# A change to a kernel

A Trainium2 kernel in Tile. Each change is traced through the code before it is run; then its result is given, and at the end why.

## The inputs

From the reference program:

~~~python
D_MODEL = 1024
BATCH = 1
SEQ = 1024
DEPTH = 2
PLE_DIM = 256
SB_HEADS = 8
SB_HEAD_DIM = 64
SB_WIDTH = SB_HEADS * SB_HEAD_DIM
RW_HEADS = 8
RW_HEAD_DIM = 64
RW_WIDTH = RW_HEADS * RW_HEAD_DIM
RW_DECAY_LORA = 64
RW_AAA_LORA = 64
RW_GATE_LORA = 160
RW_GN_EPS = 64e-5
RW_IN = 3 * RW_WIDTH + RW_DECAY_LORA + RW_AAA_LORA + RW_GATE_LORA
HYB_IN = 3 * SB_WIDTH + RW_IN
HYB_OUT = SB_WIDTH + RW_WIDTH
MLA_HEADS = 16
MLA_NOPE = 64
MLA_ROPE = 32
MLA_V = 64
MLA_Q_RANK = 384
MLA_KV_RANK = 256
MLA_DOWN = MLA_Q_RANK + MLA_KV_RANK + MLA_ROPE
ROPE_THETA = 10000.0
FFN_DIM = 2816
CONV_WIDTH = 3
Q_BLOCK = 128
NORM_EPS = 1e-6
N_EVEN = (DEPTH + 1) // 2
N_ODD = DEPTH // 2
kernel_name = "hybrid_sb_rwkv7_mla_convglu"
F32 = jnp.float32
~~~

The reference program's inputs, by name, type and shape:

~~~text
x: float32 [1, 1024, 1024]
p: float32 [2, 1, 1024, 256]
positions: int32 [1, 1024]
attn_norm: float32 [2, 1024]
ffn_norm: float32 [2, 1024]
ffn_w_in: float32 [2, 1024, 5632]
ffn_conv_w: float32 [2, 3, 2816]
ffn_conv_b: float32 [2, 2816]
ffn_w_out: float32 [2, 2816, 1024]
ple_w_proj: float32 [2, 256, 1024]
ple_norm: float32 [2, 1024]
ple_gate_norm: float32 [2, 1024]
ple_w_gate: float32 [2, 1024, 1024]
hyb_w_in: float32 [1, 1024, 3360]
hyb_w_out: float32 [1, 1024, 1024]
rw_mu: float32 [1, 1824]
rw_w0: float32 [1, 512]
rw_w2: float32 [1, 64, 512]
rw_a0: float32 [1, 512]
rw_a2: float32 [1, 64, 512]
rw_g2: float32 [1, 160, 512]
rw_k_k: float32 [1, 512]
rw_k_a: float32 [1, 512]
rw_r_k: float32 [1, 8, 64]
rw_ln_w: float32 [1, 512]
rw_ln_b: float32 [1, 512]
mla_w_down: float32 [1, 1024, 672]
mla_q_norm: float32 [1, 384]
mla_kv_norm: float32 [1, 256]
mla_w_uq: float32 [1, 384, 1536]
mla_w_ukv: float32 [1, 256, 2048]
mla_w_o: float32 [1, 1024, 1024]
final_norm: float32 [1024]
~~~

## The kernel

This version passes the check below. Parts that the changes do not touch are left out, as marked.

~~~python
from contextlib import ExitStack
import numpy as np
import concourse.bacc as bacc
import concourse.bass as bass
import concourse.tile as tile
from concourse import mybir
from concourse.bass_utils import run_bass_kernel_spmd
from concourse.masks import make_identity
F32 = mybir.dt.float32
R = mybir.dt.float32r
I32 = mybir.dt.int32
BF = mybir.dt.bfloat16
AF = mybir.ActivationFunctionType
OP = mybir.AluOpType
AX = mybir.AxisListType
PSUM = bass.MemoryType.PSUM
P = 128
S = 1024
D = 1024
KD = D // P
BW = 512
NBLK = S // BW
FFN = 2816
NFT = FFN // P
NORM_EPS = 1e-6
GN_EPS = 64e-5
HEADS = 8
PAIRS = HEADS // 2
CH = 64
NCH = S // CH
LEAD = 1.0
AHEAD = 2
WAIT = 6
SB_COST = PAIRS * KD * (KD + 1) // 2
DECAY_C = float(np.exp(-0.5))
MLA_H = 16
QR = 384
KVR = 256
ROPE_HALF = 16
MLA_SCALE = 1.0 / float(np.sqrt(96.0))
COLS = {}
def _col_layout():
    at = 0
    for name, n in (
        ("attn_norm0", 8), ("attn_norm1", 8), ("ffn_norm0", 8), ("ffn_norm1", 8),
        ("ple_norm0", 8), ("ple_norm1", 8), ("ple_gate_norm0", 8), ("ple_gate_norm1", 8),
        ("final_norm", 8),
        ("conv_b0", NFT), ("conv_b1", NFT),
        ("conv_w00", NFT), ("conv_w01", NFT), ("conv_w02", NFT),
        ("conv_w10", NFT), ("conv_w11", NFT), ("conv_w12", NFT),
        ("mu_r", 4), ("mu_k", 4), ("mu_v", 4), ("mu_l", 1), ("mu_g", 2),
        ("w0", 4), ("a0", 4), ("k_k", 4), ("k_a", 4), ("r_k", 4), ("ln_w", 8), ("ln_b", 4),
        ("q_norm", 3), ("kv_norm", 2), ("inv_freq", 1), ("rope_sign", 1),
    ):
        COLS[name] = (at, n)
        at += n
    return at
NCOLS = _col_layout()
class Trunk:
    def __init__(self, ctx, tc, t):
        self.ctx, self.tc, self.nc, self.t = ctx, tc, tc.nc, t
    def constants(self):
        nc, tc = self.nc, self.tc
        cp = self.ctx.enter_context(tc.tile_pool(name="const", bufs=1))
        self.cols = cp.tile([P, NCOLS], F32, name="cols")
        nc.sync.dma_start(out=self.cols, in_=self.t["cols"])
        self.ident = cp.tile([P, P], F32, name="ident")
        make_identity(nc, self.ident)
        self.ones = cp.tile([P, P], F32, name="ones")
        nc.vector.memset(self.ones, 1.0)
        self.eps = cp.tile([P, 2], F32, name="eps")
        nc.vector.memset(self.eps[:, 0:1], NORM_EPS)
        nc.vector.memset(self.eps[:, 1:2], GN_EPS)
        self.identb = cp.tile([P, P], BF, name="identb")
        nc.vector.tensor_copy(out=self.identb, in_=self.ident)
        self.causal, self.before = [cp.tile([P, P], BF, name=n) for n in ("causal", "before")]
        for m, sign, cmp in ((self.causal, 1, OP.is_ge), (self.before, -1, OP.is_gt)):
            nc.vector.memset(m, 0.0)
            nc.gpsimd.affine_select(out=m, in_=m, pattern=[[sign, P]], base=0, channel_multiplier=-sign, compare_op=cmp, fill=-1e30)
    def col(self, name, i=0):
        at, n = COLS[name]
        return self.cols[:, at + i:at + i + 1]
    def sumsq_step(self, pool, acc, src, first):
        nc = self.nc
        if first:
            nc.scalar.activation(out=acc, in_=src, func=AF.Square)
        else:
            sq = pool.tile([P, BW], F32, name="sq", bufs=2)
            nc.scalar.activation(out=sq, in_=src, func=AF.Square)
            nc.vector.tensor_tensor(out=acc, in0=acc, in1=sq, op=OP.add)
    def rms_from(self, pool, psum, acc, n, out):
        nc = self.nc
        ps = psum.tile([P, BW], F32, name="mm")
        nc.tensor.matmul(ps, lhsT=self.ones, rhs=acc, start=True, stop=True)
        sd = pool.tile([P, BW], F32, name="sd", bufs=1)
        nc.scalar.activation(out=sd, in_=ps, func=AF.Sqrt, scale=1.0 / n, bias=self.eps[:, 0:1])
        nc.vector.reciprocal(out=out, in_=sd)
    def split(self, hi, lo, src, eng=None):
        nc = self.nc
        nc.scalar.copy(out=hi, in_=src)
        (eng or nc.gpsimd).tensor_tensor(out=lo, in0=src, in1=hi, op=OP.subtract)
    def split_scaled(self, hi, lo, src, g):
        nc = self.nc
        nc.scalar.activation(out=hi, in_=src, func=AF.Copy, scale=g)
        nc.vector.scalar_tensor_tensor(out=lo, in0=src, scalar=g, in1=hi, op0=OP.mult, op1=OP.subtract)
    def weights(self, wp, src, kt, m, tag="", rawbufs=None, bufs=None):
        nc = self.nc
        raw = wp.tile([P, kt, m], F32, name="wraw" + tag, bufs=rawbufs or self.wbufs[0])
        nc.sync.dma_start(out=raw, in_=src)
        bufs = bufs or self.wbufs[1]
        hi = wp.tile([P, kt, m], R, name="whi" + tag, bufs=bufs)
        lo = wp.tile([P, kt, m], R, name="wlo" + tag, bufs=bufs)
        self.split(hi, lo, raw)
        return hi, lo
    def mm3(self, ps, terms, first=True, last=True):
        nc = self.nc
        seq = []
        for (wh, wl), (xh, xl) in terms:
            seq += [(wh, xh), (wh, xl), (wl, xh)]
        for i, (w, x) in enumerate(seq):
            nc.tensor.matmul(ps, lhsT=w, rhs=x, start=first and i == 0, stop=last and i == len(seq) - 1)
    def linears(self, wp, pm, xs, jobs, major=False, before=None):
        ws = []
        for src, kt, m, evac in jobs:
            kp = min(kt, 4)
            ws.append([(k, kp, self.weights(wp, src[:, k:k + kp], kp, m)) for k in range(0, kt, kp)])
        blocks = [[b] for b in range(NBLK)] if major or len(jobs) > 1 else [range(NBLK)]
        for bl in blocks:
            got = []
            for (src, kt, m, evac), pieces in zip(jobs, ws):
                ps = {b: pm.tile([P, BW], F32, name="mm") for b in bl}
                for i, (k0, kp, (wh, wl)) in enumerate(pieces):
                    for b in bl:
                        xh, xl = xs[b]
                        self.mm3(ps[b][:m], [((wh[:, k], wl[:, k]), (xh[:, k0 + k], xl[:, k0 + k])) for k in range(kp)],
                                 first=i == 0, last=i == len(pieces) - 1)
                got.append((evac, ps))
            for b in bl:
                if before:
                    before(b)
                for evac, ps in got:
                    evac(b, ps[b])
    def operand(self, pool):
        return [(pool.tile([P, KD, BW], R, name="xh", bufs=NBLK), pool.tile([P, KD, BW], R, name="xl", bufs=NBLK))
                for b in range(NBLK)]
    def norm_split(self, pool, psum, h, xs, gname, row):
        accs, rb = [], []
        for b, (xh, xl) in enumerate(xs):
# ... lines 149 to 151 left out
            acc = row.tile([P, BW], F32, name="row")
# ... lines 153 to 155 left out
        def rms(b):
            rb.append(row.tile([P, BW], F32, name="row"))
            self.rms_from(pool, psum, accs[b], D, rb[b])
        return rb, rms
    def open_tail(self, ctx):
        tc = self.tc
        self.wbufs = 3, 6
        self.xp = ctx.enter_context(tc.tile_pool(name="x", bufs=NBLK))
        self.wp = ctx.enter_context(tc.tile_pool(name="w", bufs=2))
        self.sp = ctx.enter_context(tc.tile_pool(name="s", bufs=2))
        self.row = ctx.enter_context(tc.tile_pool(name="row", bufs=6))
        self.pm = ctx.enter_context(tc.tile_pool(name="mm", bufs=8, space=PSUM))
    def block_tile(self, i, dtype=F32):
        return self.mp.tile([P, BW], dtype, name="mh" if i % 2 == 0 else "ml", bufs=8)
# ... lines 170 to 176 left out
        def job(f):
            def ev(b, ps):
                bs = slice(b * BW, (b + 1) * BW)
                nc.vector.tensor_tensor(out=h[:, f, bs], in0=h[:, f, bs], in1=ps, op=OP.add)
            return t[name][f], KD, P, ev
        self.in_groups(xs, [job(f) for f in range(KD)])
    def in_groups(self, xs, jobs, head=3, tail=3, before=None):
        n = len(jobs)
        cuts = [0, head] + list(range(head + 1, n - tail + 1)) + [n]
        for a, b in zip(cuts, cuts[1:]):
            if a < b:
                self.linears(self.wp, self.pm, xs, jobs[a:b], before=None if a else before)
    def conv_glu(self, h, layer):
# ... lines 190 to 195 left out
        def gate_up(i):
            gt = sp.tile([P, 2 + S], F32, name="gt")
# ... lines 198 to 200 left out
            def gate(b, ps):
                nc.vector.tensor_tensor(out=gt[:, 2 + b * BW:2 + (b + 1) * BW], in0=ps, in1=rb[b], op=OP.mult)
            def up(b, ps):
                o = b * BW
                u = sp.tile([P, BW], F32, name="u")
                nc.vector.tensor_tensor(out=u, in0=ps, in1=rb[b], op=OP.mult)
                c0 = sp.tile([P, BW], F32, name="c0")
# ... lines 208 to 217 left out
        for c in range(NFT // group):
# ... lines 219 to 232 left out
            for b in range(NBLK):
                bs = slice(b * BW, (b + 1) * BW)
                for f in range(KD):
                    ps = pm.tile([P, BW], F32, name="mm")
# ... lines 237 to 239 left out
    def ple(self, h, layer):
        nc, t = self.nc, self.t
        wp, sp, pm = self.wp, self.sp, self.pm
        ph = [sp.tile([P, S], R, name="ph", tag="gt") for k in range(2)]
        pl = [[sp.tile([P, BW], R, name="pl", tag=("u", "c0")[k]) for b in range(NBLK)] for k in range(2)]
        for b in range(NBLK):
            bs = slice(b * BW, (b + 1) * BW)
            for k in range(2):
                praw = wp.tile([P, BW], F32, name="praw", tag="wraw", bufs=self.wbufs[0])
# ... lines 249 to 251 left out
        eacc = [self.row.tile([P, BW], F32, name="row") for b in range(NBLK)]
        for f in range(KD):
            wh, wl = self.weights(wp, t["ple_w_proj"][layer, f], 2, P)
            for b in range(NBLK):
                bs = slice(b * BW, (b + 1) * BW)
                ps = pm.tile([P, BW], F32, name="mm")
# ... lines 258 to 263 left out
        def before(b):
            rms(b)
            eb.append(self.row.tile([P, BW], F32, name="row"))
            self.rms_from(sp, pm, eacc[b], D, eb[b])
        def job(f):
            def ev(b, ps):
                bs = slice(b * BW, (b + 1) * BW)
                g = sp.tile([P, BW], F32, name="g", tag="u")
                nc.vector.tensor_tensor(out=g, in0=ps, in1=rb[b], op=OP.mult)
                nc.scalar.activation(out=g, in_=g, func=AF.Sigmoid)
                nc.vector.scalar_tensor_tensor(out=e[f][b], in0=e[f][b], scalar=self.col(f"ple_norm{layer}", f),
                                               in1=eb[b], op0=OP.mult, op1=OP.mult)
                nc.vector.tensor_tensor(out=g, in0=g, in1=e[f][b], op=OP.mult)
                nc.vector.tensor_tensor(out=h[:, f, bs], in0=h[:, f, bs], in1=g, op=OP.add)
            return t["ple_w_gate"][layer, f], KD, P, ev
        self.in_groups(xs, [job(f) for f in range(KD)], before=before)
    def final(self, h, out):
        nc, sp = self.nc, self.sp
        for b in range(NBLK):
            bs = slice(b * BW, (b + 1) * BW)
            acc = self.row.tile([P, BW], F32, name="row")
            r = self.row.tile([P, BW], F32, name="row")
# ... lines 286 to 293 left out
    def rope_tables(self, sp, cosb, sinb, ssgn):
# ... lines 295 to 304 left out
        half_pi = sp.tile([P, 1], F32, name="half_pi", bufs=1)
        nc.vector.memset(half_pi, float(np.pi / 2))
        for b in range(NBLK):
            bs = slice(b * BW, (b + 1) * BW)
            pos = sp.tile([P, BW], I32, name="pos", tag="u")
            nc.sync.dma_start(out=pos, in_=t["positions"][0:1, bs].to_broadcast((P, BW)))
            ang = sp.tile([P, BW], F32, name="ang", tag="u")
            nc.vector.tensor_copy(out=ang, in_=pos)
            nc.vector.tensor_scalar(out=ang, in0=ang, scalar1=self.col("inv_freq"), scalar2=None, op0=OP.mult)
            k = sp.tile([P, BW], F32, name="turns", tag="c0")
# ... lines 315 to 324 left out
    def mla_front(self, ctx, h, close_h):
        nc, tc, t = self.nc, self.tc, self.t
        wp, sp, pm, row = self.wp, self.sp, self.pm, self.row
        cosb, sinb = [sp.tile([P, S], F32, name=n, tag="gt") for n in ("cosb", "sinb")]
# ... lines 329 to 333 left out
        cp = ctx.enter_context(tc.tile_pool(name="mla_c", bufs=1, side="right"))
        qn = [cp.tile([P, 3, S], R, name=f"qn{i}") for i in range(2)]
        kvn = [cp.tile([P, 2, S], R, name=f"kvn{i}") for i in range(2)]
        krope = cp.tile([P, S], R, name="krope")
        def down(c, accs, f, src):
            def ev(b, ps):
                nc.vector.tensor_tensor(out=c[f][b], in0=ps, in1=rb[b], op=OP.mult)
                self.sumsq_step(sp, accs[b], c[f][b], f == 0)
            return t["mla_w_down"][src], KD, P, ev
        lat = []
        for nt in (3, 2):
            lat.append(([[self.block_tile(b) for b in range(NBLK)] for f in range(nt)],
                        [row.tile([P, BW], F32, name="row") for b in range(NBLK)]))
        def rotated(b, ps):
            bs = slice(b * BW, (b + 1) * BW)
            kr = self.block_tile(b)
            nc.vector.tensor_tensor(out=kr[64:], in0=ps[64:], in1=rb[b][64:], op=OP.mult)
            t1 = sp.tile([P, BW], F32, name="t1", tag="u")
            t2 = sp.tile([P, BW], F32, name="t2", tag="c0")
            nc.vector.tensor_tensor(out=t1[64:96], in0=kr[64:96], in1=cosb[64:96, bs], op=OP.mult)
            nc.vector.tensor_tensor(out=t2[64:96], in0=kr[96:128], in1=ssgn[b][96:128], op=OP.mult)
            nc.vector.tensor_tensor(out=t1[64:96], in0=t1[64:96], in1=t2[64:96], op=OP.add)
            self.split(krope[64:96, bs], krope[96:128, bs], t1[64:96], eng=nc.vector)
# ... lines 357 to 359 left out
        for (c, accs), dst, gname in zip(lat, (qn, kvn), ("q_norm", "kv_norm")):
            nt = len(c)
            for b in range(NBLK):
                bs = slice(b * BW, (b + 1) * BW)
                r = row.tile([P, BW], F32, name="row")
# ... lines 365 to 370 left out
    def mla_rope(self, qn, cosb, sinb):
# ... lines 372 to 374 left out
        for g in range(2):
            ws = [self.weights(wp, t["mla_w_uq"][8 + 2 * g + j], 3, P) for j in range(2)]
            for b in range(NBLK):
                bs = slice(b * BW, (b + 1) * BW)
                pr = []
                for wh, wl in ws:
                    ps = pm.tile([P, BW], F32, name="mm")
                    self.mm3(ps, [((wh[:, k], wl[:, k]), (qn[0][:, k, bs], qn[1][:, k, bs])) for k in range(3)])
                    pr.append(ps)
                a = [sp.tile([P, BW], F32, name=f"ra{j}", tag=("u", "c0")[j % 2]) for j in range(4)]
# ... lines 385 to 397 left out
    def mla_attention(self, qn, kvn, krope, qrope):
        nc, tc, t = self.nc, self.tc, self.t
        with ExitStack() as ctx:
            cp = ctx.enter_context(tc.tile_pool(name="at_c", bufs=1))
            wp = ctx.enter_context(tc.tile_pool(name="at_w", bufs=2))
            sp = ctx.enter_context(tc.tile_pool(name="at_s", bufs=2))
            qp = ctx.enter_context(tc.tile_pool(name="at_q", bufs=4))
            vp = ctx.enter_context(tc.tile_pool(name="at_v", bufs=2))
            pm = ctx.enter_context(tc.tile_pool(name="at_p", bufs=3, space=PSUM))
            ps_ = ctx.enter_context(tc.tile_pool(name="at_ps", bufs=3, space=PSUM))
            po = ctx.enter_context(tc.tile_pool(name="at_po", bufs=2, space=PSUM))
            mask = cp.tile([P, BW], F32, name="mask")
# ... lines 410 to 412 left out
            kh = [cp.tile([P, S], R, name=f"kh{i}") for i in range(4)]
            kl = [cp.tile([P, S], R, name=f"kl{i}") for i in range(4)]
# ... lines 415 to 419 left out
            def prep(p):
                if p % 2 == 0:
                    v = vp.tile([P, KD, 4 * 64], F32, name="v")
                    wh, wl = self.weights(wp, t["mla_w_uv"][p // 2], 2, 256, tag="v", rawbufs=1, bufs=1)
                    for tt in range(KD):
                        ts = slice(tt * P, (tt + 1) * P)
                        ps = pm.tile([P, BW], F32, name="mm")
# ... lines 427 to 429 left out
                qh = [qp.tile([P, S], R, name="qh") for e in range(2)]
                ql = [qp.tile([P, S], R, name="ql") for e in range(2)]
# ... lines 432 to 435 left out
                for (w, kt, src, dh, dl) in ((t["mla_w_uk"][p], 2, kvn, [kh[i] for i in ki], [kl[i] for i in ki]),
                                             (t["mla_w_uq"][p], 3, qn, qh, ql)):
                    wh, wl = self.weights(wp, w, kt, P, tag="q", rawbufs=2, bufs=2)
                    for b in range(NBLK):
                        bs = slice(b * BW, (b + 1) * BW)
                        ps = pm.tile([P, BW], F32, name="mm")
# ... lines 442 to 446 left out
                for e in range(2):
                    mx = sp.tile([P, 8, 2], F32, name="mx")
                    nm = sp.tile([P, 8], F32, name="nm")
                    for i in range(8):
                        for c in range(i // 4 + 1):
                            n = BW if c < i // 4 else (i % 4 + 1) * P
                            ps = pm.tile([P, BW], F32, name="mm")
# ... lines 454 to 457 left out
                            else:
                                junk = sp.tile([P, BW], mybir.dt.bfloat16, name="junk", bufs=1)
# ... lines 460 to 463 left out
                    pt = pm.tile([P, BW], F32, name="mm")
                    nc.tensor.transpose(out=pt[:8, :P], in_=nm, identity=self.ident)
                    nmr = sp.tile([P, P], R, name="nmr")
# ... lines 467 to 469 left out
            def attend(p):
                qh, ql, ki = q[p]
                v = vg[p // 2]
                for b in range(NBLK):
                    nj = 4 * (b + 1)
                    op_ = po.tile([P, BW], F32, name="o")
                    acc = [sp.tile([P, BW], F32, name=f"acc{e}") for e in range(2)]
                    w0 = [None, None]
                    for j in range(nj):
# ... lines 479 to 483 left out
                        for e in range(2):
                            s = ps_.tile([P, BW], F32, name="s")
# ... lines 486 to 490 left out
                            w = sp.tile([P, BW], F32, name="w", bufs=6)
# ... lines 492 to 506 left out
                    den = pm.tile([P, BW], F32, name="mm")
                    for e in range(2):
                        nc.tensor.matmul(den[64 * e:64 * e + 64], lhsT=self.ones[:, :64], rhs=acc[e], start=True, stop=True)
                    rec = sp.tile([P, BW], F32, name="rec")
# ... lines 511 to 519 left out
    def hybrid_constants(self, ctx):
        nc, tc, t = self.nc, self.tc, self.t
        cp = ctx.enter_context(tc.tile_pool(name="hconst", bufs=1))
        self.hc = c = {}
        c["omu"] = cp.tile([P, 19], F32, name="omu")
# ... lines 525 to 528 left out
        c["block"] = cp.tile([P, P], F32, name="block")
# ... lines 530 to 532 left out
        for name, cmp in (("after", OP.is_gt), ("from", OP.is_ge)):
            c[name] = m = cp.tile([P, CH], F32, name=name)
# ... lines 535 to 538 left out
        c["rk"] = cp.tile([P, PAIRS, P], F32, name="rk")
        for p in range(PAIRS):
            nc.vector.tensor_scalar(out=c["rk"][:, p], in0=c["block"], scalar1=self.col("r_k", p), scalar2=None, op0=OP.mult)
        c["egc"] = cp.tile([P, NCH, PAIRS], F32, name="egc")
# ... lines 543 to 547 left out
    def hybrid(self, h, close_h, open_blocks):
        with ExitStack() as ctx:
            self.hybrid_constants(ctx)
            self.hybrid_in(h, close_h)
            open_blocks()
            o = [[self.block_tile(b) for b in range(NBLK)] for k in range(KD)]
            self.hybrid_mix(o)
        return o
    def hybrid_in(self, h, close_h):
        nc, tc, t, hc, hd = self.nc, self.tc, self.t, self.hc, self.hd
        with ExitStack() as ctx:
            xp = ctx.enter_context(tc.tile_pool(name="hy_x", bufs=1))
            wp = ctx.enter_context(tc.tile_pool(name="hy_w", bufs=2))
            sp = ctx.enter_context(tc.tile_pool(name="hy_s", bufs=1))
            pm = ctx.enter_context(tc.tile_pool(name="hy_p", bufs=4, space=PSUM))
            pk = ctx.enter_context(tc.tile_pool(name="hy_pk", bufs=1, space=PSUM))
            pa = ctx.enter_context(tc.tile_pool(name="hy_pa", bufs=2, space=PSUM))
            row = ctx.enter_context(tc.tile_pool(name="hy_row", bufs=4))
            self.wbufs = 2, 3
            xs = self.operand(xp)
            lora = xp.tile([P, S], F32, name="lora")
            rb, rms = self.norm_split(sp, pm, h, xs, "attn_norm0", row)
            close_h()
            hc["keep"] = xp.tile([P, BW // CH, CH], F32, name="keep")
            nc.vector.memset(hc["keep"], 1.0)
            nc.vector.memset(hc["keep"][:, :, 0:1], 0.0)
            hc["wa"] = xp.tile([P, 512], F32, name="wa")
            nc.sync.dma_start(out=hc["wa"], in_=t["rw_wa"])
            tp = ctx.enter_context(tc.tile_pool(name="hy_t", bufs=1, side="right"))
            def mixed(src, m, mu, omu, done, first=False):
                pf = sp.tile([P, 1 + S], F32, name="pf", bufs=1)
                nc.vector.memset(pf[:m, 0:1], 0.0)
                def ev(b, ps):
                    o = b * BW
                    nc.vector.tensor_tensor(out=pf[:m, 1 + o:1 + o + BW], in0=ps[:m], in1=rb[b][:m], op=OP.mult)
                    part = sp.tile([P, BW], F32, name="part", tag="sq", bufs=2)
                    nc.scalar.activation(out=part[:m], in_=pf[:m, 1 + o:1 + o + BW], func=AF.Copy, scale=omu[:m])
                    out = done(b)
                    nc.vector.scalar_tensor_tensor(out=out[:m], in0=pf[:m, o:o + BW], scalar=mu[:m], in1=part[:m],
                                                   op0=OP.mult, op1=OP.add)
                self.linears(wp, pm, xs, [(src, KD, m, ev)], first, before=rms if first else None)
            mixed(t["hyb_w_in"][0], P, self.col("mu_l"), hc["omu"][:, 12:13], lambda b: lora[:, b * BW:(b + 1) * BW], first=True)
            nc.scalar.activation(out=lora[0:64], in_=lora[0:64], func=AF.Tanh)
            def rwkv(p):
                tiles = {}
                for j, (name, off) in enumerate((("r", 0), ("k", 4), ("v", 8))):
                    got = []
                    def done(b):
                        got.append(tp.tile([P, BW], F32, name="x" + name, bufs=2 if name == "v" else 4))
                        return got[-1]
                    mixed(t["hyb_w_in"][1 + 3 * p + j], P, self.col("mu_" + name, p), hc["omu"][:, off + p:off + p + 1], done)
                    tiles[name] = got
                for b in range(NBLK):
                    self.rwkv_prepare(tp, pk, pa, lora, p, b, tiles["v"][b], tiles["r"][b], tiles["k"][b])
            def gate_in():
                got = [[], []]
                for j, m in enumerate((P, 32)):
                    w = t["hyb_w_in"][1 + 3 * PAIRS] if m == P else t["hyb_w_gl"]
                    def done(b):
                        got[j].append(tp.tile([P, BW], F32, name="xg", tag="xr", bufs=4))
                        return got[j][-1]
                    mixed(w, m, self.col("mu_g", j), hc["omu"][:, 13 + j:14 + j], done)
                raw, gh, gl, raw1 = [tp.tile([P, 512], F32 if n[0] == "r" else R, name="g2" + n, tag="xk", bufs=4)
# ... lines 611 to 615 left out
                gs = tp.tile([P, 512], R, name="g2s", tag="xv", bufs=2)
                nc.scalar.copy(out=gs[:96], in_=raw1[:96])
                nc.vector.tensor_tensor(out=gs[32:64], in0=raw1[32:64], in1=gs[32:64], op=OP.subtract)
                for b in range(NBLK):
# ... lines 620 to 622 left out
                    xh, xl = [tp.tile([P, BW], R, name="sg" + n, tag="sg", bufs=2) for n in "hl"]
                    xs1 = tp.tile([P, BW], R, name="sgs", tag="a", bufs=2)
# ... lines 625 to 628 left out
                    for p in range(PAIRS):
                        cols = slice(p * P, (p + 1) * P)
                        ps = pa.tile([P, BW], F32, name="aux")
                        self.mm3(ps, [((gh[:, cols], gl[:, cols]), (xh, xl))], last=False)
                        nc.tensor.matmul(ps, lhsT=gs[:96, cols], rhs=xs1[:96], start=False, stop=True)
                        out = tp.tile([P, BW], F32, name="gate", tag="em", bufs=2)
                        nc.scalar.copy(out=out, in_=ps)
                        nc.sync.dma_start(out=hd["gate"][p, :, b * BW:(b + 1) * BW], in_=out)
            def stick(p):
                for j, name in enumerate(("sq", "sk", "sv")):
                    def ev(b, ps):
                        bs = slice(b * BW, (b + 1) * BW)
                        st = tp.tile([P, BW], F32, name="st", bufs=2)
                        nc.vector.scalar_tensor_tensor(out=st, in0=ps, scalar=0.125 if name == "sq" else 1.0, in1=rb[b],
                                                       op0=OP.mult, op1=OP.mult)
                        if name == "sv":
                            tr = pa.tile([P, BW], F32, name="aux")
                            for i in range(4):
                                nc.tensor.transpose(out=tr[:, i * P:(i + 1) * P], in_=st[:, i * P:(i + 1) * P], identity=self.ident)
                            st = tp.tile([P, BW], F32, name="stv", tag="vs", bufs=2)
                            nc.scalar.copy(out=st, in_=tr)
                            nc.sync.dma_start(out=hd[name][p, :, bs], in_=st)
                        else:
                            hl = [tp.tile([P, BW], R, name="st" + x) for x in "hl"]
# ... lines 653 to 669 left out
    def rwkv_prepare(self, tp, pk, pa, lora, p, b, v, r, k):
        nc, hc, hd = self.nc, self.hc, self.hd
        bs = slice(b * BW, (b + 1) * BW)
        n = BW // CH
        ch = lambda x: x.rearrange("p (c t) -> p c t", t=CH)
        cols = slice(p * P, (p + 1) * P)
        def temp(name, shape=None, bufs=1):
            return tp.tile(shape or [P, BW], F32, name=name, bufs=bufs)
        tr = pa.tile([P, BW], F32, name="aux")
# ... lines 679 to 688 left out
        for i, (dst, bias) in enumerate(((sg, "w0"), (a, "a0"))):
            rows = slice(64 * i, 64 * i + 64)
            ps = pa.tile([P, BW], F32, name="aux")
# ... lines 692 to 698 left out
        nc.vector.memset(ep[:, :, 0:1], 1.0)
        nc.scalar.activation(out=ep[:, :, 1:], in_=ch(gs), func=AF.Exp, scale=-DECAY_C)
        nc.scalar.activation(out=em, in_=gs, func=AF.Exp, scale=DECAY_C)
        nc.vector.tensor_copy(out=hc["egc"][:, b * n:(b + 1) * n, p], in_=ep[:, :, CH])
# ... lines 703 to 706 left out
        ps = pa.tile([P, BW], F32, name="aux")
        nc.tensor.matmul(ps, lhsT=hc["block"], rhs=sq, start=True, stop=True)
        nc.vector.tensor_scalar(out=sq, in0=ps, scalar1=1e-24, scalar2=None, op0=OP.max)
        nc.vector.reciprocal(out=sq, in_=sq)
        nc.vector.scalar_tensor_tensor(out=sq, in0=k, scalar=kk, in1=sq, op0=OP.mult, op1=OP.mult)
        nc.vector.tensor_tensor(out=ch(ar[:, 0]), in0=ch(sq), in1=ep[:, :, 0:CH], op=OP.mult)
        nc.vector.tensor_tensor(out=ch(ar[:, 1]), in0=ch(r), in1=ep[:, :, 1:], op=OP.mult)
        nc.vector.scalar_tensor_tensor(out=sg, in0=k, scalar=kk, in1=a, op0=OP.mult, op1=OP.mult)
        for e, rows in enumerate((slice(0, 64), slice(64, 128))):
            nc.gpsimd.tensor_tensor(out=bk[rows, :, 2 * e], in0=ch(sg)[rows], in1=ch(em)[rows], op=OP.mult)
        kn = temp("kn")
        nc.scalar.activation(out=kn, in_=a, func=AF.Identity, scale=self.col("k_a", p), bias=hc["omu"][:, 15 + p:16 + p])
        nc.vector.tensor_tensor(out=kn, in0=kn, in1=k, op=OP.mult)
        nc.gpsimd.tensor_tensor(out=bk[:, :, 1], in0=ch(kn), in1=ch(em), op=OP.mult)
        nc.vector.tensor_tensor(out=kn, in0=kn, in1=r, op=OP.mult)
        ps = pa.tile([P, BW], F32, name="aux")
        nc.tensor.matmul(ps, lhsT=hc["rk"][:, p], rhs=kn, start=True, stop=True)
        bv = tp.tile([P, BW], F32, name="bv", tag="sq")
# ... lines 725 to 732 left out
        for e in range(2):
            rows = slice(64 * e, 64 * e + 64)
            ps = pa.tile([P, BW], F32, name="aux")
            for c in range(n):
                nc.tensor.transpose(out=ps[:, c * CH:(c + 1) * CH], in_=bk[rows, c, e:e + 2].rearrange("p a t -> p (a t)"),
                                    identity=self.ident[rows, rows])
            (nc.vector.tensor_copy if e else nc.scalar.copy)(out=bks[:, e], in_=ch(ps))
            nc.sync.dma_start(out=hd["bk"][p, e, :, bs], in_=bks[:, e].rearrange("p c t -> p (c t)"))
        for c0 in range(0, n, 4):
# ... lines 742 to 745 left out
            for e in range(2):
                rows, other = slice(64 * e, 64 * e + 64), slice(64 - 64 * e, 128 - 64 * e)
                ps = pk.tile([P, 4, P], F32, name=f"pk{e}")
# ... lines 749 to 759 left out
    def rwkv_invert(self, tp, g):
        nc, hd = self.nc, self.hd
        H = CH // 2
        la = tp.tile([P, H, H], F32, name="la")
        x = tp.tile([P, H, H], F32, name="xinv")
# ... lines 765 to 773 left out
        for s in range(H - 1):
            m, w = H - 1 - s, s + 1
            tmp = tp.tile([P, H * H // 4], F32, name="itmp", bufs=2)
            prod = tmp[:, :m * w].rearrange("p (a b) -> p a b", b=w)
            nc.vector.tensor_tensor(out=prod, in0=la[:, s, s + 1:].unsqueeze(2).to_broadcast((P, m, w)),
                                    in1=x[:, s:s + 1, 0:w].to_broadcast((P, m, w)), op=OP.mult)
            nc.vector.tensor_tensor(out=x[:, s + 1:, 0:w], in0=x[:, s + 1:, 0:w], in1=prod, op=OP.subtract)
        xt = tp.tile([P, H, H], F32, name="xinvt", tag="la")
        nc.vector.tensor_copy(out=xt, in_=x.rearrange("p a b -> p b a"))
        xd = self.tc.dram_tile([2, P, H * H], F32, name=f"xinv{g}")
        for i, src in enumerate((x, xt)):
            nc.sync.dma_start(out=xd[i], in_=src.rearrange("p a b -> p (a b)"))
        return xd
    def rwkv_merge(self, tp, pa, g, xd):
        nc, hd = self.nc, self.hd
        H = CH // 2
        for p in range(2):
            full = tp.tile([P, NCH, CH], F32, name="xfull")
            a21 = tp.tile([P, NCH, H], F32, name="a21")
            x1 = tp.tile([P, NCH, H], F32, name="x1")
            px = tp.tile([P, NCH, H], F32, name="px")
            for e in range(2):
                row = 64 * e
                nc.gpsimd.memset(full[row + H:row + 2 * H, :, 0:H], 0.0)
                nc.sync.dma_start(out=a21[row:row + H], in_=hd["at"][2 * g + p, row:row + H].rearrange("s (c t) -> s c t", t=CH)[:, :, H:])
                for b in range(2):
                    lane = ((p * 2 + e) * 2 + b) * NCH
                    part = xd[:, lane:lane + NCH].rearrange("i c (s t) -> i s c t", t=H)
                    nc.sync.dma_start(out=full[row + H * b:row + H * b + H, :, H * b:H * b + H], in_=part[1])
                    if b == 0:
                        nc.sync.dma_start(out=x1[row:row + H], in_=part[0])
            for e in range(2):
                top, bot = slice(64 * e, 64 * e + H), slice(64 * e + H, 64 * e + 2 * H)
                ps = pa.tile([P, NCH, H], F32, name="aux")
                for c in range(NCH):
                    nc.tensor.matmul(ps[bot, c], lhsT=a21[top, c], rhs=x1[top, c], start=True, stop=True)
                nc.scalar.copy(out=px[bot], in_=ps[bot])
                ps = pa.tile([P, NCH, H], F32, name="aux")
                for c in range(NCH):
                    nc.tensor.matmul(ps[top, c], lhsT=px[bot, c], rhs=full[bot, c, H:], start=True, stop=True)
                nc.scalar.activation(out=full[top, :, H:], in_=ps[top], func=AF.Copy, scale=-1.0)
            nc.sync.dma_start(out=hd["xt"][2 * g + p], in_=full.rearrange("p c t -> p (c t)"))
    def hybrid_mix(self, o):
        tc = self.tc
        with ExitStack() as ctx:
            rp = ctx.enter_context(tc.tile_pool(name="rw_p", bufs=1))
            pc = ctx.enter_context(tc.tile_pool(name="rw_ps", bufs=1, space=PSUM))
            pz = ctx.enter_context(tc.tile_pool(name="mix_z", bufs=2, space=PSUM))
            pw = ctx.enter_context(tc.tile_pool(name="mix_w", bufs=2, space=PSUM))
            y = rp.tile([P, NCH, PAIRS, 64], F32, name="y")
            chain = self.rwkv_chain(ctx, pc, y)
            first, second = self.stick_breaking(ctx, pz, pw, o)
            finish = self.rwkv_out(ctx, pw, y, o)
            units = [(p, i, e) for p in range(PAIRS) for i in range(KD) for e in range(2)]
            total = sum(i + 1 for _, i, _ in units)
            done, steps, due = 0, 0, []
            for n, unit in enumerate(units):
                if n == 0:
                    for u in units[:AHEAD]:
                        first(*u)
                if n + AHEAD < len(units):
                    first(*units[n + AHEAD])
                done += unit[1] + 1
                while steps < 3 * NCH and steps * total * LEAD < done * 3 * NCH:
                    next(chain)
                    steps += 1
                    if steps % (3 * NCH // NBLK) == 0:
                        next(finish)
                        due.append(n + WAIT)
                second(*unit)
                if due and n >= due[0]:
                    next(finish)
                    due.pop(0)
            for _ in finish:
                pass
    def rwkv_chain(self, ctx, pp, y):
        nc, tc, hc, hd = self.nc, self.tc, self.hc, self.hd
        W = 2
        wp = ctx.enter_context(tc.tile_pool(name="rc_w", bufs=2))
        sp = ctx.enter_context(tc.tile_pool(name="rc_s", bufs=2))
        zp = ctx.enter_context(tc.tile_pool(name="rc_z", bufs=1))
        rho = [zp.tile([P, 2, PAIRS, W, CH], F32, name=f"rho{i}") for i in range(2)]
        xbd = [zp.tile([P, PAIRS, W, P], F32, name=f"xbd{i}") for i in range(2)]
        for z in rho + xbd:
            nc.gpsimd.memset(z, 0.0)
        halves = even, odd = slice(0, 64), slice(64, 128)
        def stacks(c):
            st = sp.tile([P, 2, 2, PAIRS, 64], F32, name="stacks", bufs=3)
            for e, rows in enumerate((odd, even)):
                src = hd["vr"][:, rows, c * CH:(c + 1) * CH].rearrange("q p i -> p q i")
                for j in range(2):
                    nc.sync.dma_start(out=st[rows, j, e], in_=src)
            return st[:, 0], st[:, 1]
        def window(c):
            ts = slice(c * CH, (c + W) * CH)
            i = (c // W) % 2
            rv, qq, bk = [wp.tile([P, 2, PAIRS, W, CH], F32, name=n) for n in ("rv", "qq", "bk")]
            for dst, n in ((rv, "rv"), (bk, "bk"), (qq, "qq")):
                for e in range(2):
                    nc.sync.dma_start(out=dst[:, e], in_=hd[n][:, e, :, ts].rearrange("q p (c t) -> p q c t", t=CH))
            for e, rows in enumerate(halves):
                nc.sync.dma_start(out=rho[i][rows, e], in_=hd["rho"][:, rows, ts].rearrange("q p (c t) -> p q c t", t=CH))
                for d in range(W):
                    nc.sync.dma_start(out=xbd[i][rows, :, d, rows],
                                      in_=hd["xt"][:, rows, (c + d) * CH:(c + d + 1) * CH].rearrange("q p t -> p q t"))
            return rv, qq, bk, rho[i], xbd[i]
        sv, uv = stacks(0)
        ahead = window(0)
        nc.vector.memset(sv[even, 0], 0.0)
        nc.vector.memset(sv[odd, 1], 0.0)
        for c in range(NCH):
            w = c % W
            if w == 0:
                rv, qq, bk, rh, xb = ahead
                if c + W < NCH:
                    ahead = window(c + W)
            ps = pp.tile([P, PAIRS, 64], F32, name="ch", bufs=2)
            for p in range(PAIRS):
                for e in range(2):
                    nc.tensor.matmul(ps[halves[e], p], lhsT=rv[:, e, p, w], rhs=sv[:, e, p], start=True, stop=True)
            rs = sp.tile([P, PAIRS, 64], F32, name="rs")
            nc.scalar.activation(out=rs, in_=ps, func=AF.Copy, scale=-1.0)
            yield
            ps = pp.tile([P, PAIRS, 64], F32, name="ch", bufs=2)
            for p in range(PAIRS):
                nc.tensor.matmul(ps[:, p], lhsT=xb[:, p, w], rhs=rs[:, p], start=True, stop=True)
            nc.scalar.copy(out=uv[even, 0], in_=ps[even])
            nc.scalar.copy(out=uv[odd, 1], in_=ps[odd])
            yield
            if c + 1 < NCH:
                nsv, nuv = stacks(c + 1)
                ps = pp.tile([P, PAIRS, 64], F32, name="ch", bufs=2)
                for p in range(PAIRS):
                    for e in range(2):
                        nc.tensor.matmul(ps[halves[e], p], lhsT=bk[:, e, p, w], rhs=uv[:, e, p], start=True, stop=True)
                for e, rows in enumerate(halves):
                    nc.vector.tensor_tensor(out=nsv[rows, e], in0=ps[rows], in1=sv[rows, e], op=OP.add)
                    nc.vector.tensor_tensor(out=nsv[rows, e], in0=nsv[rows, e],
                                            in1=hc["egc"][rows, c].unsqueeze(2).to_broadcast((64, PAIRS, 64)), op=OP.mult)
            py = pp.tile([P, PAIRS, 64], F32, name="py", bufs=1)
            for p in range(PAIRS):
                for e in range(2):
                    out = py[halves[1 - e], p]
                    nc.tensor.matmul(out, lhsT=rh[:, e, p, w], rhs=sv[:, e, p], start=True, stop=False)
                    nc.tensor.matmul(out, lhsT=qq[:, e, p, w], rhs=uv[:, e, p], start=False, stop=True)
            nc.scalar.copy(out=y[:, c], in_=py)
            if c + 1 < NCH:
                sv, uv = nsv, nuv
            yield
    def rwkv_out(self, ctx, pw, y, o):
        nc, tc, t, hc, hd = self.nc, self.tc, self.t, self.hc, self.hd
        sp = ctx.enter_context(tc.tile_pool(name="ro_s", bufs=1))
        G, n = 4, BW // CH
        bc = lambda x: x.unsqueeze(3).to_broadcast((P, G, PAIRS, 64))
        for b in range(NBLK):
            bs = slice(b * BW, (b + 1) * BW)
            groups = [slice(c, c + G) for c in range(b * n, (b + 1) * n, G)]
            def load(p):
                got = []
                for name in ("bv", "gate"):
                    got.append(sp.tile([P, BW], F32, name=name, bufs=2))
                    nc.sync.dma_start(out=got[-1], in_=hd[name][p, :, bs])
                return got
            ahead = [load(p) for p in range(2)]
            stat = sp.tile([P, 2, NCH, PAIRS], F32, name="stat")
            mean, var = stat[:, 0], stat[:, 1]
            for cs in groups:
                nc.vector.tensor_reduce(out=mean[:, cs], in_=y[:, cs], axis=AX.X, op=OP.add)
                nc.vector.tensor_scalar(out=mean[:, cs], in0=mean[:, cs], scalar1=1.0 / 64, scalar2=None, op0=OP.mult)
                nc.vector.tensor_tensor(out=y[:, cs], in0=y[:, cs], in1=bc(mean[:, cs]), op=OP.subtract)
                for c in range(cs.start, cs.stop, 2):
                    sq = sp.tile([P, 2, PAIRS, 64], F32, name="gsq")
                    nc.scalar.activation(out=sq, in_=y[:, c:c + 2], func=AF.Square)
                    nc.vector.tensor_reduce(out=var[:, c:c + 2], in_=sq, axis=AX.X, op=OP.add)
            vs = var[:, b * n:(b + 1) * n]
            nc.scalar.activation(out=vs, in_=vs, func=AF.Sqrt, scale=1.0 / 64, bias=self.eps[:, 1:2])
            nc.vector.reciprocal(out=vs, in_=vs)
            for cs in groups:
                nc.vector.tensor_tensor(out=y[:, cs], in0=y[:, cs], in1=bc(var[:, cs]), op=OP.mult)
            yield
            for p in range(PAIRS):
                bv, gate = ahead[p]
                out = o[PAIRS + p][b]
                for cs in groups:
                    at = slice((cs.start - b * n) * CH, (cs.stop - b * n) * CH)
                    ps = pw.tile([P, G, P], F32, name="tr")
                    for i in range(G):
                        nc.tensor.transpose(out=ps[0:64, i], in_=y[:, cs.start + i, p], identity=self.ident)
                    for e, rows in enumerate((slice(0, 64), slice(64, 128))):
                        view = lambda x: x[rows, at].rearrange("p (c t) -> p c t", t=CH)
                        nc.vector.scalar_tensor_tensor(out=view(out), in0=ps[0:64, :, 64 - 64 * e:128 - 64 * e],
                                                       scalar=self.col("ln_w", 2 * p + e)[0:64], in1=view(bv),
                                                       op0=OP.mult, op1=OP.add)
                nc.gpsimd.tensor_tensor(out=out, in0=out, in1=gate, op=OP.mult)
                if p + 2 < PAIRS:
                    ahead.append(load(p + 2))
            yield
    def stick_breaking(self, ctx, pz, pw, o):
        nc, tc, hd = self.nc, self.tc, self.hd
        sp = ctx.enter_context(tc.tile_pool(name="sb_s", bufs=2))
        po = ctx.enter_context(tc.tile_pool(name="sb_o", bufs=1, space=PSUM))
        zero = sp.tile([P, 1], F32, name="zero", bufs=1)
        nc.gpsimd.memset(zero, 0.0)
        def load(p):
            v = sp.tile([P, KD, P], F32, name="v")
            nc.sync.dma_start(out=v, in_=hd["sv"][p].rearrange("s (c x) -> s c x", x=P))
            sets = []
            for e in range(2):
                rows = slice(64 * e, 64 * e + 64)
                q, kh, kl = [sp.tile([P, S], R, name=n, bufs=3) for n in ("q", "kh", "kl")]
                for i, half in enumerate((slice(0, 64), slice(64, 128))):
                    nc.sync.dma_start(out=q[half].bitcast(F32), in_=hd["sq"][p, i, rows])
                    nc.sync.dma_start(out=kh[half].bitcast(F32), in_=hd["sk"][p, 0, rows])
                    nc.sync.dma_start(out=kl[half].bitcast(F32), in_=hd["sk"][p, 1, rows])
                sets.append((q, kh, kl))
            return v, sets
        pairs = [load(0)]
        weights, outs = {}, {}
        def first(p, i, e):
            if (i, e) == (2, 0) and p + 1 < PAIRS:
                pairs.append(load(p + 1))
            q, kh, kl = pairs[p][1][e]
            ts = slice(i * P, (i + 1) * P)
            n = (i + 1) * P
            stay = sp.tile([P, S + 1], F32, name="stay", bufs=4)
            take = sp.tile([P, S], F32, name="take", bufs=4)
            nc.vector.memset(stay[:, n:n + 1], 1.0)
            for c in range(0, n, BW):
                m = min(BW, n - c)
                z = pz.tile([P, BW], F32, name="z")
                nc.tensor.matmul(z[:, :m], lhsT=q[:, ts], rhs=kh[:, c:c + m], start=True, stop=False)
                if c + m == n:
                    nc.tensor.matmul(z[:, m - P:m], lhsT=self.identb, rhs=self.before, start=False, stop=False)
                nc.tensor.matmul(z[:, :m], lhsT=q[:, ts], rhs=kl[:, c:c + m], start=False, stop=True)
                nc.scalar.activation(out=stay[:, c:c + m], in_=z[:, :m], func=AF.Sigmoid, scale=-1.0)
                nc.scalar.activation(out=take[:, c:c + m], in_=z[:, :m], func=AF.Sigmoid)
            nc.vector.tensor_tensor_scan(out=stay[:, 0:n][:, ::-1], data0=stay[:, 0:n][:, ::-1], data1=zero.to_broadcast((P, n)),
                                         initial=1.0, op0=OP.mult, op1=OP.add)
            nc.vector.tensor_tensor(out=take[:, :n], in0=take[:, :n], in1=stay[:, 1:n + 1], op=OP.mult)
            weights[p, i, e] = take
        def second(p, i, e):
            take = weights.pop((p, i, e))
            w = sp.tile([P, KD, P], F32, name=f"wt{e}", bufs=1)
            for c in range(0, i + 1, 4):
                m = min(4, i + 1 - c)
                tr = pw.tile([P, 4, P], F32, name="tr")
                for j in range(m):
                    nc.tensor.transpose(out=tr[:, j], in_=take[:, (c + j) * P:(c + j + 1) * P], identity=self.ident)
                nc.scalar.copy(out=w[:, c:c + m], in_=tr[:, :m])
            outs[e] = w
            if e:
                v = pairs[p][0]
                out = po.tile([P, P], F32, name="o")
                for j in range(i + 1):
                    for h in range(2):
                        nc.tensor.matmul(out[64 * h:64 * h + 64], lhsT=v[:, j, 64 * h:64 * h + 64], rhs=outs[h][:, j],
                                         start=j == 0, stop=j == i)
                nc.vector.tensor_copy(out=o[p][i // 4][:, i % 4 * P:i % 4 * P + P], in_=out)
        return first, second
    def pool_tile(self, ctx, name, side):
        pool = ctx.enter_context(self.tc.tile_pool(name=name, bufs=1, side=side))
        return pool.tile([P, KD, S], F32, name=name)
    def open_blocks(self):
        self.mp = self.ctx.enter_context(self.tc.tile_pool(name="blocks", bufs=8, side="right"))
    def run(self):
        nc, t = self.nc, self.t
        self.constants()
        def load(src):
            def into(h):
                for b in range(NBLK):
                    bs = slice(b * BW, (b + 1) * BW)
                    for k in range(KD):
                        nc.sync.dma_start(out=h[:, k, bs], in_=src[:, k, bs])
            return into
        with ExitStack() as c_x:
            x = self.pool_tile(c_x, "x", "right")
            load(t["x"])(x)
            o = self.hybrid(x, c_x.close, self.open_blocks)
        with ExitStack() as c_mla:
            with ExitStack() as c_h, ExitStack() as c_tail:
                h = self.pool_tile(c_h, "h", "right")
                self.open_tail(c_tail)
                self.out_proj("hyb_w_out", o, load(t["x"]), h)
                self.conv_glu(h, 0)
                self.ple(h, 0)
                hd = self.tc.dram_tile([P, KD, S], F32, name="hd")
                for b in range(NBLK):
                    bs = slice(b * BW, (b + 1) * BW)
                    for k in range(KD):
                        nc.sync.dma_start(out=hd[:, k, bs], in_=h[:, k, bs])
                front = self.mla_front(c_mla, h, c_h.close)
            o = self.mla_attention(*front)
        h = self.pool_tile(self.ctx, "h1", "right")
        self.open_tail(self.ctx)
        self.out_proj("mla_w_o", o, load(hd), h)
        self.conv_glu(h, 1)
        self.ple(h, 1)
        self.final(h, t["out"])
INPUTS = ("x", "p", "positions", "cols", "ffn_w_in", "ffn_w_out", "ple_w_proj", "ple_w_gate", "hyb_w_in", "hyb_w_gl", "hyb_w_out",
          "rw_wa", "rw_g2", "mla_w_down", "mla_w_uq", "mla_w_uk", "mla_w_uv", "mla_w_o")
def _blocks(w, cols=P):
    k, m = w.shape
    return np.ascontiguousarray(w.reshape(k // P, P, m // cols, cols).transpose(2, 1, 0, 3))
def _feat(v):
    return v.reshape(-1, P).T
def layout(inputs):
    g = {k: np.asarray(v) for k, v in inputs.items()}
    a = {}
    a["x"] = np.ascontiguousarray(g["x"][0].T.reshape(KD, P, S).transpose(1, 0, 2))
    a["p"] = np.ascontiguousarray(g["p"][:, 0].transpose(0, 2, 1).reshape(2, 2, P, S).transpose(0, 2, 1, 3))
    a["ffn_w_in"] = np.stack([_blocks(w) for w in g["ffn_w_in"]])
    a["ffn_w_out"] = g["ffn_w_out"]
    a["ple_w_proj"] = np.stack([_blocks(w) for w in g["ple_w_proj"]])
    a["ple_w_gate"] = np.stack([_blocks(w) for w in g["ple_w_gate"]])
    cols = np.zeros((P, NCOLS), np.float32)
    def put(name, v):
        at, n = COLS[name]
        cols[:, at:at + n] = _feat(v)
# ... lines 1092 to 1126 left out
    put("inv_freq", np.tile(inv, P // ROPE_HALF))
    put("rope_sign", np.tile(np.repeat(np.float32([-1.0, 1.0]), ROPE_HALF), P // 32))
# ... lines 1129 to 1142 left out
def kernel(**inputs):
    arrays = layout(inputs)
    nc = bacc.Bacc("TRN2", target_bir_lowering=False, num_devices=1)
    t = {n: nc.dram_tensor(f"in_{n}", arrays[n].shape, mybir.dt.from_np(arrays[n].dtype), kind="ExternalInput").ap() for n in INPUTS}
    t["out"] = nc.dram_tensor("out_0", (P, KD, S), F32, kind="ExternalOutput").ap()
    with tile.TileContext(nc) as tc, ExitStack() as ctx:
        Trunk(ctx, tc, t).run()
    r = run_bass_kernel_spmd(nc, [{f"in_{n}": arrays[n] for n in INPUTS}], core_ids=[0])
    out = r.results[0]["out_0"]
    return np.ascontiguousarray(out.transpose(1, 0, 2).reshape(D, S).T)[None]
~~~

## The check

Each version is built for the chip and then run in the instruction-level simulator with its race detector on. The run must end, and the outputs must be finite and agree with the reference within bounds. A version can fail by a data race, a semaphore race, a deadlock, NaN or inf, wrong values, a read of memory that it has not written, or a refusal by the build. The simulator fills memory that was never written with NaN and refuses most reads of bytes that still belong to an earlier tile. Tile gives a tile its slot at its first write; tiles of one tag take their slots in the order in which the code first writes them, while other ready work may be reordered; a deadlock over slots is found when the kernel is built.

## Change 1, to the kernel above

~~~diff
--- before.py
+++ after.py
@@ -28,9 +28,9 @@
 PAIRS = HEADS // 2
 CH = 64
 NCH = S // CH
-LEAD = 1.0
+LEAD = 1.2
 AHEAD = 2
-WAIT = 6
+WAIT = 8
 SB_COST = PAIRS * KD * (KD + 1) // 2
 DECAY_C = float(np.exp(-0.5))
 MLA_H = 16
~~~

### Trace

1. The diff has one hunk, which alters two constants.
   - `LEAD` goes from 1.0 to 1.2. It is a factor in the `while` condition of `hybrid_mix`, so it sets how many times `next(chain)` is called for each stick-breaking unit. The chain touches `rw_ps` (tags `ch`, `py`), the `rc_*` pools and tile `y`.
   - `WAIT` goes from 6 to 8. It enters `due.append(n + WAIT)`, so it moves the output half of `rwkv_out`. That half touches `pw` tag `tr`, `ro_s` tags `bv` and `gate`, and `o[4..7]`. No shape, pool, tag or index changes.

2. `WAIT` first. Does a later `next(finish)` break a rotation? The first stage of `rwkv_out` calls `load(0)` and `load(1)`, which fill both slots of `bv` and of `gate`. `load(2)` is written only after pair 0's readers, inside the second stage. Two more units in between take none of these tags. The shared tag `tr` in `pw` is used by `second` and by the output stage, and each tile is written and then evacuated before the next is requested. The order of first writes stays consistent, so the delay alone closes.

3. `LEAD`: the loop totals. `units` has 4·8·2 = 64 entries. One pair of heads contributes 2·(1+…+8) = 72, so `total` = 288. `3 * NCH` = 48. The chain yields three times for each of 16 chunks, which is 48 yields.

4. The condition is `steps * total * LEAD < done * 3 * NCH`. With 1.0 it reads steps < done/6. At the last unit done = 288, so steps runs to exactly 48. With 1.2 it reads steps < done/7.2.
   - First unit: done = 1, and 0 < 48 holds, so one step is taken; then 345.6 < 48 fails.
   - Second unit: done = 2, and 345.6 < 96 fails, so no step.
   - Middle: two pairs give done = 144, so steps is 20. In p = 2 the units add 1,1,2,2,3,3,4,4 (done 164) and then 5 (done 169, n = 40). 23·345.6 = 7948.8 < 8112 holds, so steps becomes 24.

5. At n = 40, `steps % (3 * NCH // NBLK) == 0` is 24 % 24, so `next(finish)` runs the statistics for b = 0. Chunks 0 to 7 are complete after 24 steps, so `y[:, 0:8]` is written. `due` holds 48, and the output of block 0 follows at n = 48. Block 0 is sound.

6. Last unit: done = 288 and the right side is 13824. 39·345.6 = 13478.4 passes, so steps becomes 40. Then 40·288·1.2 = 13824, and `<` fails. Could rounding admit one more step? The double for 1.2 lies about 4e-17 below it, so 11520 times that is about 5e-13 below 13824, less than half a unit in the last place there, and it rounds to 13824.0. Even one extra step would leave 41, short of 48.

7. Does anything run the remaining eight chain steps? After the loop come only `for _ in finish:` and `pass`, and those lines drain `finish`. No line drains `chain`. Forty steps are 13 full chunks (0 to 12) plus the first third of chunk 13, up to the `yield` after `rs`. `nc.scalar.copy(out=y[:, c], in_=py)` sits in the third part, so `y[:, 13]`, `y[:, 14]` and `y[:, 15]` have no writer.

8. Does a reader exist? The drain resumes `rwkv_out` at b = 1, where n = 8 and G = 4 give groups 8:12 and 12:16. The second group runs `nc.vector.tensor_reduce(out=mean[:, cs], in_=y[:, cs], axis=AX.X, op=OP.add)` over chunks 12 to 15. No other line writes these chunks of `y` earlier; the in-place subtract comes after this read. Three of the four chunks read are therefore unwritten on every schedule.

9. What do those bytes hold? `y` is `[P, 16, 4, 64]` in F32, 16 KiB per partition, in `rw_p`, opened once `hybrid_in` has closed its own pools. `hy_x` there held two `xh` and two `xl` of 16 KiB each, among others, so the released space plausibly carries an earlier tile's data, and the simulator refuses that read. Were the bytes fresh they would be NaN, and the same read would still be of unwritten memory.

10. Remaining places. `window(14)` is loaded at c = 12 and goes unread; `rs` of chunk 13 also goes unread. Neither blocks a slot that anything later requests. No wait depends on the missing chain steps, since Tile orders only instructions that were traced. No deadlock appears.

11. Weighing: the unfinished chain is certain, and its first consequence is the mean reduction over `y[:, 12:16]`. If the bytes belonged to no earlier tile, it is still a read of unwritten memory. The forecast is a read of memory that was never written or still holds another tile's data.

Verdict before the run: it reads memory that it has not written, or goes out of bounds (chance of passing: 2 in 100).

### Result

The version read memory that it had not written, or went out of bounds.

~~~text
RuntimeError: Attempt to read data for sbuf tensor y_4030 (id: 601) accessed memory that's potentially conflicting with
  - xh_161 (line 144, 
~~~

## Trying a fix

Steps 6 to 9 found this fault. The tensor refused is `y_4030` (id 601), read for chunks 13 to 15; `xh_161`, line 144, is the earlier tile. `LEAD` = 1.2 ends at 40 steps. The eight missing must be traced before `finish` is drained, which keeps both constants.

~~~diff
--- before.py
+++ after.py
@@ -845,4 +845,6 @@
                     next(finish)
                     due.pop(0)
+            for _ in chain:
+                pass
             for _ in finish:
                 pass
~~~

The added loop takes the eight yields left, so chunks 13, 14 and 15 are copied into `y` before the statistics of block 1 read it. Block 0 has had both its stages by n = 48. The chain tail uses only its own pools, `rw_ps` and the `rc_*` ones, in unchanged order, so no tile or bank is added. The small risk is a changed schedule that exposes an ordering fault. Chance of passing: 94 in 100.

The patched version passed the check.

The pass confirms that draining `chain` before `finish` cures the fault, with `LEAD` = 1.2 and `WAIT` = 8 kept (not run on a chip). It gives up spreading the last eight steps over the units. Two corrections: "read for chunks 13 to 15" is not in the message, and the code's second group reads 12 to 15; "uses only its own pools" omits the write into `y` in `rw_p` and the read of `hc["egc"]`.

## Why change 1 failed

The rule comes from the code. With `LEAD` at or above 48/47 (about 1.02), 47·288·`LEAD` is no longer below 13824 at the last unit, so the chain is unfinished when the loop ends. The original 1.0 reached step 48 at that unit, which protected the undrained generator.

A chip would be harmed too: by the code, tokens 832 to 1023 would be normalised from leftover bytes (not run).

The trace in hindsight. Steps 6 to 8 decided it, and their counts hold: 40 steps at the last unit, with the product rounding to 13824. The intermediate counts recompute too: 20 steps at done = 144, 24 at n = 40, output of block 0 at n = 48. Step 9 left open whether the bytes were fresh or an earlier tile's; it called reuse of `hy_x` space plausible without an address sum, and the message settles it by naming an earlier tile of that pool. The patched version's pass bears out step 7: the drain was what the loop lacked. The deciding steps rested on no left-out line.

To carry over. When a change alters a pacing constant that decides how often a generator is advanced, compute the step count at the last trip and check that the generator is finished or drained before the last of its output is read.
